# A change to a kernel

A Trainium2 kernel in Tile. Each change is traced through the code before it is run; then its result is given, and at the end why.

## The inputs

From the reference program:

~~~python
D_MODEL = 1024
BATCH = 1
SEQ = 128
DEPTH = 2
DEC_BATCH = 1
DEC_SEQ = 1024
PAST_LEN = 128
GRID_W = 64
HEAD_DIM = 64
NA_WIDTH = D_MODEL // 4
NA_HEADS = NA_WIDTH // HEAD_DIM
NA_WIN_R = 8
NA_WIN_C = 16
MLA_WIDTH = D_MODEL // 2
MLA_V = 64
MLA_HEADS = MLA_WIDTH // MLA_V
MLA_NOPE = 64
MLA_ROPE = 32
MLA_Q_RANK = 3 * D_MODEL // 8
MLA_KV_RANK = D_MODEL // 4
SGU_WIDTH = D_MODEL // 4
SGU_GROUPS = 4
SGU_CHUNK = 128
D_FF = 11 * D_MODEL // 4
CONV_W = 3
ROPE_THETA = 10000.0
EPS = 1e-6
Q_BLOCK = 128
NEG_INF = -1e30
NA_SCALE = HEAD_DIM ** -0.5
MLA_SCALE = (MLA_NOPE + MLA_ROPE) ** -0.5
PROJ_SIZES = (NA_WIDTH, NA_WIDTH, NA_WIDTH, MLA_Q_RANK, MLA_KV_RANK, MLA_ROPE, 2 * SGU_WIDTH)
IN_WIDTH = sum(PROJ_SIZES)
kernel_name = 'hybrid_na_mla_sgu_diffusion_step'
~~~

The reference program's inputs, by name, type and shape:

~~~text
x_prompt: float32 [1, 128, 1024]
x_sample: float32 [1, 1024, 1024]
cache_na_k: float32 [1, 2, 128, 4, 64]
cache_na_v: float32 [1, 2, 128, 4, 64]
cache_mla_ckv: float32 [1, 2, 128, 256]
cache_mla_krope: float32 [1, 2, 128, 32]
c: float32 [1, 1024]
c_ctx: float32 [1024]
w_mod: float32 [2, 1024, 6144]
b_mod: float32 [2, 6144]
g_mix: float32 [2, 1024]
w_in: float32 [2, 1024, 1952]
na_rpb: float32 [2, 4, 15, 31]
g_cq: float32 [2, 384]
w_uq: float32 [2, 384, 768]
g_ckv: float32 [2, 256]
w_ukv: float32 [2, 256, 1024]
g_sgu: float32 [2, 256]
w_sgu: float32 [2, 4, 128, 128]
b_sgu: float32 [2, 4, 128]
w_out: float32 [2, 1024, 1024]
g_ffn: float32 [2, 1024]
w_ffn_in: float32 [2, 1024, 5632]
ffn_conv_w: float32 [2, 3, 5632]
ffn_conv_b: float32 [2, 5632]
w_ffn_out: float32 [2, 2816, 1024]
g_final: float32 [1024]
~~~

## The kernel

This version passes the check below. Parts that the changes do not touch are left out, as marked.

~~~python
from contextlib import ExitStack
import numpy as np
import concourse.bass as bass
import concourse.tile as tile
from concourse import mybir
from concourse._compat import with_exitstack
F32 = mybir.dt.float32
F32R = mybir.dt.float32r
I32 = mybir.dt.int32
BF16 = mybir.dt.bfloat16
AF = mybir.ActivationFunctionType
ALU = mybir.AluOpType
AX = mybir.AxisListType
PSUM = bass.MemoryType.PSUM
DRAM = bass.MemoryType.DRAM
L = 2
D = 1024
T = 1152
G = 384
EPS = 1e-6
NEG = -1e30
NA_SCALE = 0.125
MLA_SCALE = float(np.float32(96.0) ** np.float32(-0.5))
FF = 22
# ... lines 25 to 33 stand in the diff
NS = 3
V_GM, V_GF, V_GCQ, V_GCKV, V_CB, V_CW, V_BM, V_GFIN = 0, 8, 16, 19, 21, 65, 197, 245
NVEC = 253
def wtiles(c):
    n = 8 * CHUNKS[c]
    per = 8 if c == LAST else {2: 8, 3: 6}[CHUNKS[c]]
# ... lines 40 to 51 left out
class WeightStream:
# ... lines 53 to 58 left out
    def _load(self, j):
        while len(self.loaded) <= j and len(self.loaded) < len(self.e):
            ap, n, kind = self.e[len(self.loaded)]
            raw = self.K.wr.tile([128, 1024], F32, tag="wraw", name="wraw")
            self.K.nc.sync.dma_start(out=raw[:, 0:n], in_=ap)
            self.loaded.append(raw)
    def _split(self, j):
        if j in self.split or j >= len(self.e) or self.e[j][2] == "raw":
            return
        self._load(j)
# ... lines 69 to 74 left out
        self.K.hilo(hl[0], hl[1], self.loaded[j][:, 0:n], pool=True)
        self.split[j] = hl
    def next(self):
        j = self.i
        self.i += 1
        self._load(j + 1)
# ... lines 81 to 83 left out
        self._load(j + 2)
        raw = self.loaded[j]
        self.loaded[j] = None
        return self.split.pop(j, None), raw
class Feat:
# ... lines 89 to 91 left out
    def _unit(self, g, k, p):
# ... lines 93 to 95 left out
        return self.s[u // 3][:, (u % 3) * G:(u % 3 + 1) * G]
    def h(self, k, g):
        return self._unit(g, k, 0)
    def l(self, k, g):
        return self._unit(g, k, 1)
class Wide:
    def __init__(self, hh, hl):
        self.hh, self.hl = hh, hl
    def h(self, k, g):
        return self.hh[k][:, g * G:(g + 1) * G]
    def l(self, k, g):
        return self.hl[k][:, g * G:(g + 1) * G]
class Kern:
    def __init__(self, ctx, tc, io):
        self.ctx, self.tc, self.nc, self.io = ctx, tc, tc.nc, io
        P = lambda name, bufs, **kw: ctx.enter_context(tc.tile_pool(name=name, bufs=bufs, **kw))
        self.cp = P("cst", 1)
# ... lines 113 to 116 left out
        self.ptp = P("pt", 2)
        self.tmp_p = P("tmp", 3)
        self.sq_p = P("sq", 2)
        self.st_p = P("st", 6)
        self.dp = P("dr", 1, space=DRAM)
# ... lines 122 to 124 left out
    def slot(self, name, dt=F32):
        return self.sp.tile([128, T], dt, tag="s", name=name)
    def tmp(self, name="tmp", dt=F32):
        return self.tmp_p.tile([128, 512], dt, tag="tmp", name=name)
    def sqt(self):
        return self.sq_p.tile([128, G], F32, tag="sq", name="sq")
    def st(self, name):
        return self.st_p.tile([128, 32], F32, tag="st", name=name)
# ... lines 133 to 139 stand in the diff
        last = len(order) - 1
        for i, k in enumerate(order):
            mm(ps, wh(k), xh(k), start=(i == 0), stop=False)
            mm(ps, wh(k), xl(k), start=False, stop=False)
# ... lines 144 to 151 stand in the diff
        self.imask = c[:, C_IM:C_IM + 10]
        self.ones = c[:, C_ON:C_ON + 3]
        self.zero = c[:, C_ON + 3:C_ON + 4]
        self.vec = [self.cp.tile([128, NVEC], F32, name=f"vec{l}") for l in range(L)]
        self.mod = [self.cp.tile([128, 48, 2], F32, name=f"mod{l}") for l in range(L)]
        self.mpart = self.cp.tile([128, 48, 2], F32, name="mpart")
        self.a1 = [self.cp.tile([128, 8, 2], F32, name=f"a1_{l}") for l in range(L)]
        self.a2 = [self.cp.tile([128, 8, 2], F32, name=f"a2_{l}") for l in range(L)]
        self.junk = self.cp.tile([128, 1024], BF16, name="junk")
# ... lines 161 to 167 stand in the diff
        for i in range(2):
            t = self.ptp.tile([128, 1024], F32, tag="pt", name="sc")
            nc.scalar.dma_start(out=t, in_=bass.AP(tensor=cc.tensor, offset=cc[i].offset, ap=[[0, 128], [1, 1024]]))
            nc.scalar.activation(out=t, in_=t, func=AF.Silu)
            self.sc.append(t)
    def mod_tile(self, l, t, conds=(0, 1), raw=None):
        nc = self.nc
        if raw is None:
            raw = self.wm.tile([128, 1024], F32, tag="wm", name="wm")
            nc.sync.dma_start(out=raw, in_=self.io["wmodT"][l, t])
        for c in conds:
            i = nc.vector.scalar_tensor_tensor(
                out=self.junk[:, 0:1024], in0=raw, scalar=1.0, in1=self.sc[c], op0=ALU.mult, op1=ALU.mult,
                accum_out=self.mpart[:, t, c:c + 1])
        return i
    def mod_finish(self, l, c0, c1, conds=(0, 1)):
        nc = self.nc
        s = slice(8 * c0, 8 * c1)
        for c in conds:
            nc.vector.tensor_tensor(out=self.mod[l][:, s, c], in0=self.mpart[:, s, c],
                                    in1=self.vec[l][:, V_BM + 8 * c0:V_BM + 8 * c1], op=ALU.add)
            for chunk, a, gcol in ((1, self.a1[l], V_GM), (4, self.a2[l], V_GF)):
                if c0 <= chunk < c1:
                    nc.vector.scalar_tensor_tensor(
                        out=a[:, :, c], in0=self.mod[l][:, 8 * chunk:8 * chunk + 8, c], scalar=1.0,
                        in1=self.vec[l][:, gcol:gcol + 8], op0=ALU.add, op1=ALU.mult)
    def m(self, l, chunk, k, cond):
        return self.mod[l][:, 8 * chunk + k, cond:cond + 1]
    @staticmethod
    def segs(g):
        return [(0, 128, 1), (128, 384, 0)] if g == 0 else [(g * G, (g + 1) * G, 0)]
    def rsqrt(self, ps, n):
        nc = self.nc
        v, y, t = self.st("rv")[:, 0:n], self.st("ry")[:, 0:n], self.st("rt")[:, 0:n]
        nc.vector.tensor_scalar(out=v, in0=ps, scalar1=EPS, scalar2=None, op0=ALU.add)
        nc.vector.tensor_scalar(out=y.bitcast(I32), in0=v.bitcast(I32), scalar1=1, scalar2=None,
                                op0=ALU.logical_shift_right)
        nc.vector.tensor_scalar(out=y.bitcast(I32), in0=y.bitcast(I32), scalar1=-1.0,
                                scalar2=float(0x5F3759DF), op0=ALU.mult, op1=ALU.add)
        for _ in range(3):
            nc.vector.tensor_tensor(out=t, in0=y, in1=y, op=ALU.mult)
# ... lines 209 to 227 stand in the diff
            t = self.sqt()
            sq(t)
            (eng or nc.gpsimd).tensor_tensor(out=self.srcs[g][0], in0=self.srcs[g][0], in1=t, op=ALU.add)
    def stats(self, srcs, onecol, ps):
        for j in range(3):
            for i, s in enumerate(srcs):
                self.nc.tensor.matmul(ps[:, j:j + 1], s[:, j * 128:(j + 1) * 128], self.ones[:, onecol:onecol + 1],
                                      start=(i == 0), stop=(i == len(srcs) - 1))
    def bcast(self, ps, y):
# ... lines 237 to 247 stand in the diff
        return self.pT.tile([128, 512], F32, tag="T", name=name)
    def obank(self, name):
        return self.pO.tile([128, 512], F32, tag="O", name=name)
    def anybank(self, name):
        self.nb += 1
        return self.sbank(name) if self.nb % 2 else self.bank(name)
    def norm_group(self, x, l, a, shc, g, f, R=None):
# ... lines 255 to 271 stand in the diff
                 lambda k: f.h(k, g), lambda k: f.l(k, g), n, order)
    def xw(self, ps, f, t, W, w, n=8):
        o = slice((t % 3) * 128, (t % 3 + 1) * 128)
        self.mm3(ps, lambda k: f.h(k, t // 3)[:, o], lambda k: f.l(k, t // 3)[:, o],
                 lambda k: W[0](k), lambda k: W[1](k), n)
    def proj(self, W, f, n=8, w=128, order=(0, 1, 2)):
        for g in order:
            ps = self.bank("pj")[:, 0:G]
            self.wx(ps, W, f, g, n, w)
            yield g, slice(g * G, (g + 1) * G), ps
    def tok_weights(self, kper, w):
        his, los = [], []
        for k0 in range(0, 8, kper):
# ... lines 285 to 291 stand in the diff
        return f(his), f(los)
    def mixer(self, l, box):
        f, norm = box.pop()
        odram = self.dp.tile([4, 128, T], F32, name=f"odram{l}")
        mix = self.sgu(l, f, odram, (1, 2, 0) if l == 0 else (0, 1, 2), norm)
        norm = None
        cq, ckv, sums = self.latents(l, f)
# ... lines 299 to 301 left out
        sums = None
# ... lines 303 to 308 left out
    def sgu(self, l, f, odram, order, norm):
        nc, io = self.nc, self.io
# ... lines 311 to 315 left out
                out=misc[64 * h:64 * h + 64, 512:768].rearrange("p (a b) -> p a b", b=128),
                in_=bass.AP(tensor=bs.tensor, offset=bs[l, h].offset, ap=[[0, 64], [256, 2], [1, 128]]))
        gs = io["gsgu"]
        nc.scalar.dma_start(out=misc[:, 768:1024],
                            in_=bass.AP(tensor=gs.tensor, offset=gs[l].offset, ap=[[0, 128], [1, 256]]))
# ... lines 321 to 342 stand in the diff
            va = vg[t // 3][:, (t % 3) * 256:(t % 3) * 256 + 256]
            nc.scalar.activation(out=va, in_=ps[:, 0:256], func=AF.Gelu_apprx_tanh)
            sq = self.tmp("vsq")
            nc.scalar.activation(out=sq[:, 0:256], in_=va, func=AF.Square, accum_out=ss[:, t:t + 1])
            if t == 0:
                nc.vector.tensor_copy(self.krtok[:, 0, :], ps[:, 256:288])
                nc.gpsimd.dma_start(out=io["nkr"][l], in_=self.krtok[:, 0, :])
            else:
                r = self.tmp("kr")
                nc.vector.tensor_tensor(out=r[:, 0:64], in0=ps[:, 256:320], in1=tabk[:, (t - 1) * 64:t * 64],
# ... lines 353 to 359 stand in the diff
        def mix():
            oc = [self.slot("oc") for _ in range(2)]
            vt = lambda t: vg[t // 3][:, (t % 3) * 256:(t % 3) * 256 + 256]
            for t in range(9):
                nc.vector.scalar_tensor_tensor(out=vt(t), in0=vt(t), scalar=y[:, t:t + 1], in1=misc[:, 768:1024],
                                               op0=ALU.mult, op1=ALU.mult)
            for t0 in range(0, 9, 3):
                for gp in range(2):
                    ps = self.bank("mx")
# ... lines 369 to 373 left out
                    mt = self.tmp("mt")
                    b = misc[:, 512 + gp * 128:512 + gp * 128 + 128].unsqueeze(1).to_broadcast([128, 3, 128])
                    r3 = lambda a: a[:, 0:G].rearrange("p (t x) -> p t x", x=128)
                    nc.vector.tensor_tensor(out=r3(mt), in0=r3(ps), in1=b, op=ALU.add)
                    cs = slice(t0 * 128, (t0 + 3) * 128)
                    nc.gpsimd.tensor_tensor(out=oc[gp][:, cs], in0=mt[:, 0:G], in1=u[gp][:, cs], op=ALU.mult)
# ... lines 380 to 382 left out
    def latents(self, l, f):
        nc = self.nc
        raws, sums = [], []
        for n in (3, 2):
            s = self.slot("ssum")
            for i in range(n):
                W, _ = self.W.next()
                r = self.slot("lat")
                for g, cs, ps in self.proj(W, f):
                    nc.vector.tensor_copy(r[:, cs], ps)
                    if i == 0:
                        nc.scalar.activation(out=s[:, cs], in_=r[:, cs], func=AF.Square)
                    else:
                        t = self.tmp("lsq")
                        nc.scalar.activation(out=t[:, 0:G], in_=r[:, cs], func=AF.Square)
                        nc.gpsimd.tensor_tensor(out=s[:, cs], in0=s[:, cs], in1=t[:, 0:G], op=ALU.add)
                raws.append(r)
                if l == 0:
                    self.mod_some(0, KN["ml"])
            sums.append(s)
        return raws[:3], raws[3:], sums
    def lat_norm(self, l, cq, ckv, sums):
        nc, vec = self.nc, self.vec[l]
        for g in range(3):
            cs = slice(g * G, (g + 1) * G)
            for raws, onecol, gcol, bank in ((ckv, 2, V_GCKV, self.obank), (cq, 1, V_GCQ, self.sbank)):
                R = self.rstd([sums[onecol - 1][:, cs]], onecol, bank("R"))
                for k, r in enumerate(raws):
                    nc.vector.scalar_tensor_tensor(out=r[:, cs], in0=r[:, cs], scalar=vec[:, gcol + k:gcol + k + 1],
                                                   in1=R, op0=ALU.mult, op1=ALU.mult)
        for k in range(2):
            nc.sync.dma_start(out=self.io["nckv"][l, k], in_=ckv[k][:, 0:128])
    def emit_T(self, u, i):
# ... lines 416 to 418 left out
        Tt = self.bank("T")
        for b, (s, pc) in enumerate(blocks):
            nc.tensor.transpose(Tt[:, b * 128:(b + 1) * 128], u["P"][s][:, pc:pc + 128], self.I)
        if i % 2 == 0:
            u["pt"] = self.ptp.tile([128, 1024], F32, tag="pt", name="PT")
        PT = u["pt"][:, (i % 2) * 512:(i % 2) * 512 + n]
        (nc.scalar.copy if u["cp"][i] == "A" else nc.vector.tensor_copy)(PT, Tt[:, 0:n])
        u["PT"][i] = PT
    def emit_PV(self, u, i):
# ... lines 428 to 431 left out
        PT = u["PT"].pop(i)
        for w, c0, n, o0, grp in u["pv"][i]:
            u["nop"][grp] += 1
            nc.tensor.matmul(u["O"][64 * grp:64 * grp + 64, o0:o0 + n], w, PT[:, c0:c0 + n],
                             start=(u["nop"][grp] == 1), stop=(u["nop"][grp] == u["tot"][grp]))
    def emit_fin(self, u):
        nc = self.nc
        O = u["O"]
        r = self.st("rr")
        nc.vector.reciprocal(r[:, 0:2], u["sm"][:, 0:2])
        for s in range(2):
            nc.tensor.matmul(O[64 * s:64 * s + 64, 256:384], r[:, s:s + 1].to_broadcast([128, 64]), self.I,
                             start=True, stop=True)
        c = self.tmp("cb")
        nc.scalar.copy(c[0:64, 0:256], O[64:128, 0:256])
        nc.vector.tensor_tensor(out=c[0:64, 0:256], in0=O[0:64, 0:256], in1=c[0:64, 0:256], op=ALU.add)
        d = u.get("dst")
        d = c[0:64, 256:512] if d is None else d
        for s in range(2):
            cs = slice(s * 128, s * 128 + 128)
            nc.vector.tensor_tensor(out=d[:, cs], in0=c[0:64, cs], in1=O[64 * s:64 * s + 64, 256:384], op=ALU.mult)
        if "dma" in u:
            nc.sync.dma_start(out=u["dma"], in_=d)
    def run_units(self, units):
        prev = None
        for u in units + [None]:
            nb = len(prev["tb"]) if prev else 0
            done_t = done_pv = 0
            def step(upto):
                nonlocal done_t, done_pv
                while done_pv < upto:
                    while done_t < min(done_pv + 4, nb):
# ... lines 464 to 467 left out
            if u:
                u["tot"] = [0, 0]
                for b in u["pv"]:
                    for *_, grp in b:
# ... lines 472 to 477 left out
            if prev:
                self.emit_fin(prev)
                for fn in prev.get("after", ()):
                    fn()
            prev = u
# ... lines 483 to 506 stand in the diff
        def head(h):
            i, hh = h // 2, h % 2
            ck = self.tmp("ck")
# ... lines 510 to 536 stand in the diff
            for j in range(2):
                ps = self.pT.tile([128, 512], F32, tag="T", name="bp")
                nc.tensor.matmul(ps[:, 0:448], self.Perm, Tr[:, j * 448:(j + 1) * 448], start=True, stop=True)
                nc.vector.tensor_tensor(out=BE[:, j * 448:(j + 1) * 448].rearrange("p (r c) -> p r c", c=64),
                                        in0=ps[:, 0:448].rearrange("p (r c) -> p r c", c=64),
                                        in1=self.cmask.unsqueeze(1).to_broadcast([128, 7, 64]), op=ALU.add)
            nc.gpsimd.memset(BI[:, 0:128], 0.0)
            nc.gpsimd.tensor_tensor(out=BI[:, 128:768].rearrange("p (r c) -> p r c", c=64),
                                    in0=BE[:, 128:768].rearrange("p (r c) -> p r c", c=64),
                                    in1=self.imask.unsqueeze(2).to_broadcast([128, 10, 64]), op=ALU.add)
            st["b", h] = (BE, BI)
        def S(h, j, u, s):
            QH, QL, KS = st[h]
            BE, BI = st["b", h]
            a = min(max(2 * j - 4, 0), 8) if j in (0, 1, 6, 7) else 2 * j - 4
            inner = 2 <= j <= 5
            nk = 5 if inner else 4
            p0, p1 = self.sbank("S"), self.sbank("S")
            base = KS[:, 0:1]
            c0 = 128 + a * 64
            kseg = bass.AP(tensor=KS.tensor, offset=base.offset, ap=[list(KS.ap[0]), [c0, 2], [1, 128]])
            qs = slice(128 + 128 * j, 256 + 128 * j)
            n1 = (nk - 1) * 128
            o = p0[:, 0:256].rearrange("p (a b) -> p a b", b=128)
            for i, Q in enumerate((QH, QL)):
                nc.tensor.matmul(o, Q[:, qs], kseg, start=(i == 0), stop=(i == 1))
            for i, Q in enumerate((QH, QL)):
                nc.tensor.matmul(p1[:, 0:n1], Q[:, qs], KS[:, c0 + 128:c0 + nk * 128], start=(i == 0), stop=(i == 1))
            P = self.slot("P")
            mx = self.st("mx")
# ... lines 567 to 572 left out
            for i, (src, b, o, n) in enumerate(parts):
                nc.vector.tensor_tensor_reduce(out=P[:, o:o + n], in0=src, in1=b, op0=ALU.add, op1=ALU.min, scale=1.0,
                                               scalar=(mx[:, i - 1:i] if i else 3e38), accum_out=mx[:, i:i + 1])
            if s == 0:
                u["sm"] = self.st("sm")
            n = 128 + nk * 128
            nc.scalar.activation(out=P[:, 0:n], in_=P[:, 0:n], func=AF.Exp, bias=mx[:, i:i + 1], scale=-1.0,
# ... lines 580 to 582 left out
        bias(0)
        Wv = [self.W.next()[0] for _ in range(2)]
        Wv = [lambda k, p=p, Wv=Wv: Wv[k // 4][p][:, k % 4 * 256:k % 4 * 256 + 256] for p in range(2)]
        V = [self.slot("V") for _ in range(3)]
        vt = lambda kt: V[kt // 4][:, (kt % 4) * 256:(kt % 4) * 256 + 256]
        nc.scalar.dma_start(out=vt(0), in_=io["cav"][l])
        for t in range(9):
            ps = self.bank("pva")[:, 0:256]
            self.xw(ps, f, t, Wv, 256)
            nc.scalar.copy(vt(t or 9), ps)
            if l == 0:
                self.mod_some(0, KN["mva"])
            if t == 0:
                nc.sync.dma_start(out=io["nv"][l], in_=vt(9))
# ... lines 597 to 621 left out
        def ctx_half(i):
            ps = self.pT.tile([128, 512], F32, tag="T", name="cS")
            for hh in range(2):
                QH, QL, _ = st[2 * i + hh]
# ... lines 626 to 654 left out
    def ctx_pv(self, n, V):
# ... lines 656 to 661 left out
        PT = self.tmp("cPT")
        nc.scalar.copy(PT[:, 0:w], Tt[:, 0:w])
        O = self.obank("cO")
        at = lambda j, o: O[64 * (j % 2):64 * (j % 2) + 64, o + (j // 2) * 128:o + (j // 2) * 128 + 128]
# ... lines 666 to 672 left out
    def mla(self, l, cq, ckv):
        nc, io = self.nc, self.io
        lo, hi = slice(0, 64), slice(64, 128)
# ... lines 676 to 724 left out
        def vprep():
            C1 = m["C1"]
            W, raw = self.W.next()
# ... lines 728 to 742 left out
    def mla_run(self, l, m):
        nc, io = self.nc, self.io
        lo, hi = slice(0, 64), slice(64, 128)
# ... lines 746 to 758 left out
        def kprep(pr):
            W, raw = self.W.next()
            ps = self.pT.tile([128, 512], F32, tag="T", name="ko")
# ... lines 762 to 775 left out
        def qprep(h):
            W, _ = self.W.next()
            QH, QL = self.slot("mqh", F32R), self.slot("mql", F32R)
# ... lines 779 to 787 left out
        def S(h, j, u, s):
            if s == 0 and u.get("pre"):
                u["pre"]()
            QH, QL = qs[h]
# ... lines 792 to 795 left out
            for b in range(3):
                o = self.sbank("S")[:, 0:G]
                cs = slice(b * G, (b + 1) * G)
# ... lines 799 to 808 left out
        def ctx_att(half):
            ps = self.pT.tile([128, 512], F32, tag="T", name="cS")
# ... lines 811 to 813 left out
            self.ctx_pv(4, lambda j: vown[:, (half * 4 + j) * 64:(half * 4 + j + 1) * 64])
            for j in range(2):
                nc.scalar.copy(ob[half * 2 + j][:, 0:128], self.ctx_o[:, j * 128:(j + 1) * 128])
        units = []
        for h in range(8):
            for p in range(4):
# ... lines 820 to 825 left out
                u = {"S": lambda u, s, h=h, p=p: S(h, 2 * p + s, u, s), "tb": tb, "pv": pv, "P": {}, "PT": {},
                     "cp": CP_MLA, "h": h, "p": p}
# ... lines 828 to 850 left out
    def out_proj(self, l, ob, odram):
        nc, io = self.nc, self.io
# ... lines 853 to 861 left out
        order = [0, 1, 6, 7, 2, 3, 4, 5]
        for k in order:
            oh[k], ol[k] = self.slot("oh", F32R), self.slot("ol", F32R)
            self.hilo(oh[k], ol[k], o[k])
            o[k] = None
        for i in range(4):
            ob[i] = None
        x = []
        for k in range(8):
# ... lines 871 to 877 stand in the diff
            self.wx(p, W, of, g, order=order)
            self.resid(x[m], p, l, 2, m, g)
            self.sq_add(m, x[m], g)
            while todo and todo[0][0] <= m and todo[0][1] <= g:
                todo.pop(0)[2]()
        todo = []
        for m in range(6):
            W, _ = self.W.next()
            for g in range(3):
                blk(m, W, g)
        W6, W7 = self.W.next()[0], self.W.next()[0]
        f = Feat(self)
        for g in range(3):
            blk(6, W6, g)
            blk(7, W7, g)
            todo.append((6, g + 1, lambda g=g: self.norm_group(x, l, self.a2[l], 3, g, f)))
        todo.pop(0)[2]()
        return x, [f]
    def resid(self, x, ps, l, chunk, m, g):
        for c0, c1, cond in self.segs(g):
            self.nc.vector.scalar_tensor_tensor(out=x[:, c0:c1], in0=ps[:, c0 - g * G:c1 - g * G],
                                                scalar=self.m(l, chunk, m, cond), in1=x[:, c0:c1],
                                                op0=ALU.mult, op1=ALU.add)
    def conv(self, l, ps, prev, ft, acc, g):
        nc, vec = self.nc, self.vec[l]
        w = lambda i: vec[:, V_CW + 44 * i + ft:V_CW + 44 * i + ft + 1]
        c = g * G
        nc.scalar.activation(out=acc[:, c:c + G], in_=ps[:, 0:G], func=AF.Identity, scale=w(1),
                             bias=vec[:, V_CB + ft:V_CB + ft + 1])
        def tap(i, p, s, d, n):
            nc.vector.scalar_tensor_tensor(out=acc[:, d:d + n], in0=p[:, s:s + n], scalar=w(i), in1=acc[:, d:d + n],
                                           op0=ALU.mult, op1=ALU.add)
        for a, b in ((0, 128), (128, G)) if g == 0 else ((0, G),):
            tap(0, ps, a, c + a + 1, b - a - 1)
            tap(2, ps, a + 1, c + a, b - a - 1)
        if g:
            tap(0, prev, G - 1, c, 1)
            tap(2, ps, 0, c - 1, 1)
    def ffn(self, l, x, box):
        nc = self.nc
        f = box.pop()
# ... lines 919 to 922 left out
        for op in SCHED:
            if op[0] == "in":
                i = op[1]
                Ws, accs, last = [None] * 2, [None] * 2, [None] * 2
                todo = [(j, g) for g in range(3) for j in range(2)] if i == 0 else \
                    [(j, g) for j in range(2) for g in range(3)]
                for j, g in todo:
                    ft = i + FF * j
                    if g == 0:
                        Ws[j], _ = self.W.next()
                        accs[j] = self.slot("acc")
                    ps = self.bank("f") if j else self.sbank("f")
                    self.wx(ps[:, 0:G], Ws[j], f, g)
                    self.conv(l, ps, last[j], ft, accs[j], g)
                    last[j] = ps
                ga, va = accs
                nc.scalar.activation(out=ga, in_=ga, func=AF.Silu)
                nc.gpsimd.tensor_tensor(out=ga, in0=ga, in1=va, op=ALU.mult)
                ah, al = self.slot("ah", F32R), self.slot("al", F32R)
                self.hilo(ah, al, ga, pool=True)
                acts[i] = (ah, al)
                if l + 1 < L:
                  with self.tc.issue_after(self.last_norm.ins):
                    while mt < 48 and mt * 22 < 48 * (i + 1):
                        self.mod_tile(l + 1, mt)
# ... lines 948 to 953 left out
            per, _ = wtiles(ci)
            af = Wide(*zip(*[acts.pop(f0 + k) for k in range(n)]))
            def blk(m, g, Ws):
                ps = self.anybank("o")
                un = lambda p: lambda k: Ws[(m * n + k) // per][p][:, (m * n + k) % per * 128:((m * n + k) % per + 1) * 128]
                self.mm3(ps[:, 0:G], un(0), un(1), lambda k: af.h(k, g), lambda k: af.l(k, g), n)
                self.resid(x[m], ps, l, 5, m, g)
            Ws = []
            if ci < LAST:
                for m in range(8):
                    if (m + 1) * n > len(Ws) * per:
                        Ws.append(self.W.next()[0])
                    for g in range(3):
                        blk(m, g, Ws)
            else:
# ... lines 969 to 975 stand in the diff
                    else:
                        self.final_group(x, g)
                for g in range(3):
                    for m in range(8):
                        blk(m, g, Ws)
                        self.sq_add(m, x[m], g)
# ... lines 982 to 989 left out
    def final_group(self, x, g):
        nc = self.nc
        R = self.rstd(self.srcs.pop(g), 0, self.obank("R"))
        cs = slice(g * G, (g + 1) * G)
        for k in range(8):
            if k % 3 == 0:
                y = self.slot("yt")
            t = y[:, k % 3 * G:(k % 3 + 1) * G]
            nc.vector.scalar_tensor_tensor(out=t, in0=x[k][:, cs], scalar=self.vec[0][:, V_GFIN + k:V_GFIN + k + 1],
                                           in1=R, op0=ALU.mult, op1=ALU.mult)
            nc.sync.dma_start(out=self.io["yT"][k, :, cs], in_=t)
    def weights(self):
        io = self.io
# ... lines 1003 to 1005 left out
        for l in range(L):
            f = io["win_f"][l]
            e += [(f[0], 1024, "hl"), (f[1], 1024, "hl")]
            for k0 in range(0, 8, 3):
                n = (min(8, k0 + 3) - k0) * 320
                e.append((io["win_v"][l, :, k0 * 320:k0 * 320 + n], n, "raw"))
# ... lines 1012 to 1014 left out
            for h in range(8):
                if h == 0:
                    e.append((io["wv"][l], 1024, "hl"))
                if h % 2 == 0:
                    e.append((io["wk"][l, h // 2], 256, "hl"))
# ... lines 1020 to 1022 left out
            for op in SCHED:
# ... lines 1024 to 1026 left out
                per, nt = wtiles(op[1])
                w = per * 128
                for _ in range(nt):
# ... lines 1030 to 1033 left out
    def mod_some(self, l, n):
        for _ in range(n):
            if self.mt < 48:
                r = self.slot("wmraw")[:, 0:1024]
                self.nc.sync.dma_start(out=r, in_=self.io["wmodT"][l, self.mt])
                self.mod_tile(l, self.mt, raw=r)
                self.mt += 1
                if self.mt == 48:
                    self.mod_finish(l, 2, 6)
    def run(self):
        nc, io = self.nc, self.io
        self.nb = 0
        self.constants()
        self.W = WeightStream(self, self.weights())
# ... lines 1048 to 1056 stand in the diff
                ps = self.sbank("ccb")
                cs = slice(j * 512, (j + 1) * 512)
                nc.tensor.matmul(ps, self.I[0:1, 0:1].to_broadcast([1, 128]), row[c][0:1, cs], start=True, stop=True)
                nc.scalar.activation(out=self.sc[c][:, cs], in_=ps, func=AF.Silu)
        row = None
        x = [self.slot("x") for _ in range(8)]
        def load_x(g):
# ... lines 1064 to 1117 stand in the diff
            x, f = self.mixer(l, f)
            f = self.ffn(l, x, f)
@with_exitstack
def hybrid_step(ctx, tc, io):
    k = Kern(ctx, tc, io)
    k.run()
# ... lines 1124 to 1130 left out
    S = np.concatenate([-sr, sr, -sc, sc], 1).astype(np.float32)
    return C, S
_SWAP = np.array(list(range(8, 16)) + list(range(0, 8)) + list(range(24, 32)) + list(range(16, 24)))
def _ktiles(w):
    K, N = w.shape
    return np.ascontiguousarray(w.reshape(K // 128, 128, N).transpose(1, 0, 2))
def _cols(v):
    return np.ascontiguousarray(v.reshape(-1, 128).T)
def _layout(a):
    d = {}
    xcat = np.concatenate([a["x_prompt"][0], a["x_sample"][0]], 0)
    d["xT"] = xcat.T.reshape(8, 128, T)
    d["wmodT"] = a["w_mod"].transpose(0, 2, 1).reshape(L, 48, 128, 1024)
    d["cc"] = np.stack([a["c"][0], a["c_ctx"]])
    d["ccT"] = d["cc"].reshape(2, 8, 128).transpose(2, 1, 0).reshape(128, 16)
    d["wsc"] = a["w_mod"][0][:, 1024:2048].reshape(8, 128, 1024)
    d["vecs"] = np.stack([np.concatenate(
# ... lines 1148 to 1160 left out
    wuq, wk, wvv, wo, wfi, wfo = [], [], [], [], [], []
    for l in range(L):
# ... lines 1163 to 1168 left out
        wk.append(np.stack([_ktiles(kv[:, 2 * p:2 * p + 2, 0:64].reshape(256, 128)).reshape(128, 256)
# ... lines 1170 to 1176 left out
        for ci, n in enumerate(CHUNKS):
            per, nt = wtiles(ci)
# ... lines 1179 to 1193 left out
    cst = np.zeros((128, NCST), np.float32)
# ... lines 1195 to 1202 left out
    ri = np.arange(10)
# ... lines 1204 to 1207 left out
    C, S = _rope_tables()
# ... lines 1209 to 1217 left out
def kernel(**inputs):
# ... lines 1219 to 1222 left out
    io = {k: nc.dram_tensor(k, v.shape, F32, kind="ExternalInput").ap() for k, v in arrays.items()}
    for k, s in _OUTS.items():
        io[k] = nc.dram_tensor(k, s, F32, kind="ExternalOutput").ap()
# ... lines 1226 to 1229 left out
    nk = r["nk"].reshape(L, 4, 64, 128).transpose(0, 3, 1, 2)
# ... lines 1231 to 1238 left out
~~~

## The check

Each version is built for the chip and then run in the instruction-level simulator with its race detector on. The run must end, and the outputs must be finite and agree with the reference within bounds. A version can fail by a data race, a semaphore race, a deadlock, NaN or inf, wrong values, a read of memory that it has not written, or a refusal by the build. The simulator fills memory that was never written with NaN and refuses most reads of bytes that still belong to an earlier tile. Tile gives a tile its slot at its first write; tiles of one tag take their slots in the order in which the code first writes them, while other ready work may be reordered; a deadlock over slots is found when the kernel is built. The race detector takes semaphore waits and drains, with what follows from them, as order. Queue order serves between TensorE's matmuls and transposes, except in the row-tile case below; on another engine it does not order a compute instruction's write after an earlier compute instruction's read, whatever the distance. It also counts as data races, when nothing orders them, two engines on one PSUM bank and 32-partition quadrant, reads included; two matmuls from different row tiles of one tiling mode into one bank and quadrant; and two Pool instructions in which different Q7 cores both read or both write the same 16 partitions, the cores being counted from each operand's start partition. A wait on an engine's compute instruction covers its earlier compute instructions. Most reads of SBUF or PSUM bytes last written under another tensor's name are refused, padding included.

## Change 1, to the kernel above

~~~diff
--- before.py
+++ after.py
@@ -25,9 +25,9 @@
 CHUNKS = [2, 2, 3, 3, 3, 3, 3, 3]
 LAST = len(CHUNKS) - 1
 AHEAD = 1
-KN = dict(mv=[2] * 9, ml=3, mq=0, mva=0, early={}, kvp=(1, 1), qp=(1, 1, 1),
+KN = dict(twp=False, wj=2, vj=(0, 0, 9), rk=1, sd={}, wk=4, ri=0, se=lambda nc, k, n: nc.gpsimd if k == 4 else nc.vector, xat=3, mv=[1] * 9, ml=2, mq=2, mva=1, early={}, kvp=(1, 1), qp=(1, 1, 1),
           after={0: "h1 b1", 1: "kv", 2: "q", 4: "h2 b2", 7: "c0 d0 d1", 8: "h3 b3 kk", 9: "kr", 12: "v", 14: "begin", 15: "c1"})
-SH_ACT, LO_DVE = (0, 2, 4, 6), (3,)
+LO_DVE = (0, 2, 4, 6)
 CP_NA, CP_MLA = "AVA", "AAAAA"
 C_I, C_P, C_CM, C_IM, C_ON = 0, 128, 256, 320, 330
 NCST = 334
@@ -133,7 +133,9 @@
     def hilo(self, hi, lo, src, pool=False):
         self.nc.scalar.copy(hi, src)
         e = self.nc.gpsimd if pool else self.nc.vector
-        e.tensor_tensor(out=lo, in0=src, in1=hi.bitcast(F32), op=ALU.subtract)
+        i = e.tensor_tensor(out=lo, in0=src, in1=hi.bitcast(F32), op=ALU.subtract)
+        if pool:
+            self.last_pool = i
     def mm3(self, ps, wh, wl, xh, xl, n, order=None):
         order = order or list(range(n))
         mm = self.nc.tensor.matmul
@@ -144,8 +146,7 @@
             mm(ps, wl(k), xh(k), start=False, stop=(i == last))
     def constants(self):
         nc, io = self.nc, self.io
-        c = self.cp.tile([128, NCST], F32, name="cst")
-        nc.sync.dma_start(out=c, in_=io["cst"])
+        c = self.cst = self.cp.tile([128, NCST], F32, name="cst")
         self.I = c[:, C_I:C_I + 128]
         self.Perm = c[:, C_P:C_P + 128]
         self.cmask = c[:, C_CM:C_CM + 64]
@@ -161,7 +162,7 @@
         self.krtok = self.cp.tile([128, 9, 32], F32, name="krtok")
     def constants2(self):
         for l in range(L):
-            self.nc.scalar.dma_start(out=self.vec[l], in_=self.io["vecs"][l])
+            self.nc.sync.dma_start(out=self.vec[l], in_=self.io["vecs"][l])
     def load_cond(self):
         nc, cc = self.nc, self.io["cc"]
         self.sc = []
@@ -209,19 +210,21 @@
             nc.vector.scalar_tensor_tensor(out=t, in0=t, scalar=-0.5, in1=v, op0=ALU.mult, op1=ALU.mult)
             self.last_rs = nc.vector.scalar_tensor_tensor(out=y, in0=t, scalar=1.5, in1=y, op0=ALU.add, op1=ALU.mult)
         return y
-    def sq_begin(self, late=None):
-        self.sumsq, self.late, self.srcs = self.slot("sumsq"), late, {}
-        self.sqx = self.slot("sqx") if late is not None else None
+    def sq_begin(self, direct):
+        self.sumsq, self.direct, self.srcs = self.slot("sumsq"), direct, {}
+        self.sqn, self.sqx = 0, None
     def sq_add(self, k, x, g, eng=None):
         nc = self.nc
         cs = slice(g * G, (g + 1) * G)
         sq = lambda o: nc.scalar.activation(out=o, in_=x[:, cs], func=AF.Square)
-        direct = (5, 6, 7) if g == self.late else ()
         if k == 0:
             self.srcs[g] = [self.sumsq[:, cs]]
             sq(self.srcs[g][0])
-        elif k in direct:
-            o = self.sqx[:, (k - 5) * G:(k - 4) * G]
+        elif k in self.direct.get(g, ()):
+            if self.sqn % 3 == 0:
+                self.sqx = self.slot("sqx")
+            o = self.sqx[:, self.sqn % 3 * G:self.sqn % 3 * G + G]
+            self.sqn += 1
             sq(o)
             self.srcs[g].append(o)
         else:
@@ -237,11 +240,12 @@
         for i in range(3):
             self.nc.tensor.matmul(ps[:, i * 128:(i + 1) * 128], y[:, i:i + 1].to_broadcast([128, 128]),
                                   self.I, start=True, stop=True)
-    def rstd(self, srcs, onecol, bank):
+    def rstd(self, srcs, onecol, bank, bcast=True):
         self.stats(srcs, onecol, bank[:, 384:387])
         y = self.rsqrt(bank[:, 384:387], 3)
-        self.bcast(bank, y)
-        return bank[:, 0:G]
+        if bcast:
+            self.bcast(bank, y)
+        return bank[:, 0:G] if bcast else (bank, y)
     def sbank(self, name):
         return self.pS.tile([128, 512], F32, tag="S", name=name)
     def bank(self, name):
@@ -255,17 +259,24 @@
         nc = self.nc
         R = self.rstd(self.srcs.pop(g), 0, self.obank("R")) if R is None else R
         for k in range(8):
-            t = self.tmp("nt")
+            t = self.tmp("nt")[:, 0:G]
+            hi, lo = f.h(k, g), f.l(k, g)
+            fused = k in LO_DVE
+            if not fused:
+                i = nc.vector.tensor_tensor(out=t, in0=x[k][:, g * G:(g + 1) * G], in1=R, op=ALU.mult)
             for c0, c1, cond in self.segs(g):
                 o = slice(c0 - g * G, c1 - g * G)
-                i = nc.vector.scalar_tensor_tensor(out=t[:, o], in0=x[k][:, c0:c1], scalar=a[:, k, cond:cond + 1],
-                                                   in1=R[:, o], op0=ALU.mult, op1=ALU.mult)
-                sh = self.m(l, shc, k, cond)
-                if k in SH_ACT:
-                    nc.scalar.activation(out=t[:, o], in_=t[:, o], func=AF.Identity, bias=sh)
+                al, sh = a[:, k, cond:cond + 1], self.m(l, shc, k, cond)
+                if fused:
+                    nc.vector.scalar_tensor_tensor(out=t[:, o], in0=x[k][:, c0:c1], scalar=al, in1=R[:, o],
+                                                   op0=ALU.mult, op1=ALU.mult)
+                    nc.scalar.activation(out=hi[:, o], in_=t[:, o], func=AF.Identity, bias=sh)
+                    i = nc.vector.scalar_tensor_tensor(out=lo[:, o], in0=t[:, o], scalar=sh, in1=hi[:, o].bitcast(F32),
+                                                       op0=ALU.add, op1=ALU.subtract)
                 else:
-                    i = nc.vector.tensor_scalar(out=t[:, o], in0=t[:, o], scalar1=sh, scalar2=None, op0=ALU.add)
-            self.hilo(f.h(k, g), f.l(k, g), t[:, 0:G], pool=k not in LO_DVE)
+                    nc.scalar.activation(out=t[:, o], in_=t[:, o], func=AF.Identity, bias=sh, scale=al)
+            if not fused:
+                self.hilo(hi, lo, t, pool=True)
         self.last_norm = i
     def wx(self, ps, W, f, g, n=8, w=128, w0=0, order=None):
         self.mm3(ps, lambda k: W[0][:, w0 + k * w:w0 + (k + 1) * w], lambda k: W[1][:, w0 + k * w:w0 + (k + 1) * w],
@@ -285,7 +296,7 @@
             n = (min(8, k0 + kper) - k0) * w
             _, raw = self.W.next()
             hi, lo = self.slot("twh", F32R), self.slot("twl", F32R)
-            self.hilo(hi[:, 0:n], lo[:, 0:n], raw[:, 0:n], pool=True)
+            self.hilo(hi[:, 0:n], lo[:, 0:n], raw[:, 0:n], pool=KN["twp"])
             his.append(hi)
             los.append(lo)
         f = lambda a: lambda k: a[k // kper][:, (k % kper) * w:(k % kper + 1) * w]
@@ -321,22 +332,9 @@
         nc.scalar.dma_start(out=tabk[:, 0:512], in_=io["tabk"])
         u = [self.slot("u") for _ in range(2)]
         Ws = [self.W.next()[0] for _ in range(2)]
-        for j, g in enumerate(order):
-            if norm:
-                norm(g)
-            if j == 2:
-                W = self.tok_weights(3, 320)
-            for i in range(2):
-                ps = self.anybank("pj")[:, 0:G]
-                self.wx(ps, Ws[i], f, g)
-                nc.scalar.activation(out=u[i][:, g * G:(g + 1) * G], in_=ps, func=AF.Gelu_apprx_tanh)
-        norm = None
-        if l == 0:
-            with self.tc.issue_after(self.last_norm.ins):
-                self.mod_some(0, 2)
         vg = [self.slot("vg") for _ in range(3)]
         ss = self.st("ss")
-        for i in range(9):
+        def vtile(i):
             t = order[i // 3] * 3 + i % 3
             ps = self.bank("pv")
             self.xw(ps[:, 0:320], f, t, W, 320)
@@ -353,7 +351,23 @@
                                         op=ALU.mult)
                 nc.gpsimd.tensor_tensor(out=self.krtok[:, t, :], in0=r[:, 0:32], in1=r[:, 32:64], op=ALU.add)
             if l == 0:
-                self.mod_some(0, KN["mv"][i])
+                if i >= 0:
+                  with self.tc.issue_after(self.last_norm.ins):
+                    self.mod_some(0, KN["mv"][i])
+        nv = 0
+        for j, g in enumerate(order):
+            if j == KN["wj"]:
+                W = self.tok_weights(3, 320)
+            for i in range(2):
+                if norm:
+                    norm(g, i)
+                ps = self.anybank("pj")[:, 0:G]
+                self.wx(ps, Ws[i], f, g)
+                nc.scalar.activation(out=u[i][:, g * G:(g + 1) * G], in_=ps, func=AF.Gelu_apprx_tanh)
+            while nv < KN["vj"][j]:
+                vtile(nv)
+                nv += 1
+        norm = None
         sm = self.st("sm")
         nc.vector.tensor_scalar(out=sm[:, 0:9], in0=ss[:, 0:9], scalar1=1.0 / 256, scalar2=None, op0=ALU.mult)
         y = self.rsqrt(sm[:, 0:9], 9)
@@ -483,24 +497,30 @@
     def na(self, l, f, odram, mla):
         nc, io = self.nc, self.io
         units = []
-        raw = {}
+        qk = {nm: self.dp.tile([4, 128, T], F32, name=f"{nm}dram{l}") for nm in "qk"}
         for nm in ("q", "k"):
             for i in range(2):
                 W, _ = self.W.next()
-                r = raw[nm, i] = self.slot(nm + "raw")
+                H, Lo = self.slot("qkh", F32R), self.slot("qkl", F32R)
                 for g, cs, ps in self.proj(W, f):
                     if nm == "k":
-                        nc.vector.tensor_copy(r[:, cs], ps)
+                        if g == 0:
+                            t = self.tmp("nk")
+                            nc.scalar.copy(t[:, 0:128], ps[:, 0:128])
+                            nc.sync.dma_start(out=io["nk"][l, i], in_=t[:, 0:128])
+                        self.hilo(H[:, cs], Lo[:, cs], ps)
                     else:
-                        nc.scalar.mul(r[:, cs], ps, -NA_SCALE)
+                        nc.scalar.mul(H[:, cs], ps, -NA_SCALE)
+                        nc.vector.scalar_tensor_tensor(out=Lo[:, cs], in0=ps, scalar=-NA_SCALE, in1=H[:, cs].bitcast(F32),
+                                                       op0=ALU.mult, op1=ALU.subtract)
+                for p, t in enumerate((H, Lo)):
+                    nc.sync.dma_start(out=qk[nm][2 * i + p], in_=t.bitcast(F32))
                 if l == 0:
                     self.mod_some(0, KN["mq"])
                 if (nm, i) in KN["early"]:
                     for z in KN["early"][nm, i]:
                         mla[z]()
-                if nm == "k":
-                    nc.sync.dma_start(out=io["nk"][l, i], in_=r[:, 0:128])
-        r = None
+        H = Lo = t = None
         kso = self.slot("kso", F32R)
         ksv = kso[:, 0:512].rearrange("p (h x) -> p h x", x=128)
         st = {}
@@ -510,27 +530,23 @@
             nc.scalar.dma_start(out=ck[:, 0:128], in_=io["cak"][l, i])
             rows = slice(64 * hh, 64 * hh + 64)
             QH, QL, KS = self.slot("QH", F32R), self.slot("QL", F32R), self.slot("KS", F32R)
-            q, k = raw["q", i][rows, :], raw["k", i][rows, :]
-            if hh:
-                raw["q", i] = raw["k", i] = None
-            for o in (0, 64):
-                nc.scalar.copy(QH[o:o + 64, :], q)
-            for o in (0, 64):
-                e = nc.gpsimd if o else nc.vector
-                e.tensor_tensor(out=QL[o:o + 64, :], in0=q, in1=QH[64 * hh:64 * hh + 64, :].bitcast(F32),
-                                op=ALU.subtract)
             other = slice(64 - 64 * hh, 128 - 64 * hh)
-            for dst_h, dst_l, src in ((KS[rows, 128:T], KS[other, 128:T], k[:, 128:T]),
-                                      (KS[rows, 0:128], KS[other, 0:128], ck[rows, 0:128]),
-                                      (ksv[rows, h, :], ksv[other, h, :], k[:, 0:128])):
-                nc.scalar.copy(dst_h, src)
-                nc.gpsimd.tensor_tensor(out=dst_l, in0=src, in1=dst_h.bitcast(F32), op=ALU.subtract)
+            for p, Q in enumerate((QH, QL)):
+                for o in (rows, other):
+                    nc.scalar.dma_start(out=Q[o, :].bitcast(F32), in_=qk["q"][2 * i + p, rows, :])
+            for p, o in enumerate((rows, other)):
+                nc.scalar.dma_start(out=KS[o, 128:T].bitcast(F32), in_=qk["k"][2 * i + p, rows, 128:T])
+                nc.scalar.dma_start(out=ksv[o, h, :].bitcast(F32), in_=qk["k"][2 * i + p, rows, 0:128])
+            nc.scalar.copy(KS[rows, 0:128], ck[rows, 0:128])
+            nc.gpsimd.tensor_tensor(out=KS[other, 0:128], in0=ck[rows, 0:128], in1=KS[rows, 0:128].bitcast(F32),
+                                    op=ALU.subtract)
             st[h] = (QH, QL, KS)
         def bias(h):
             Tr = self.wm.tile([128, 1024], F32, tag="wm", name="Tr")
             rp = io["rpbp"]
-            for half in range(2):
-                nc.gpsimd.dma_start(
+            with self.tc.issue_after(self.last_pool.ins):
+              for half in range(2):
+                  nc.gpsimd.dma_start(
                     out=Tr[64 * half:64 * half + 64, 0:896].rearrange("p (r c) -> p r c", c=64),
                     in_=bass.AP(tensor=rp.tensor, offset=rp[l, h, 1 - half].offset, ap=[[1, 64], [127, 14], [1, 64]]))
             BE, BI = self.slot("BE"), self.slot("BI")
@@ -871,7 +887,7 @@
             t = self.slot("x")
             nc.scalar.dma_start(out=t, in_=(io["xT"][k] if l == 0 else self.xdram[k]))
             x.append(t)
-        self.sq_begin(2)
+        self.sq_begin({2: (5, 6, 7)})
         of = Wide(oh, ol)
         def blk(m, W, g):
             p = self.anybank("wo")[:, 0:G]
@@ -969,7 +985,7 @@
                 f = None
                 Ws = [self.W.next()[0] for _ in range(wtiles(ci)[1])]
                 out = Feat(self)
-                self.sq_begin(2)
+                self.sq_begin({2: (5, 6, 7)})
                 def fin(g):
                     if l + 1 < L:
                         self.norm_group(x, l + 1, self.a1[l + 1], 0, g, out)
@@ -1048,9 +1064,7 @@
         row = self.slot("ccrow"), self.slot("ccrow")
         for c in range(2):
             nc.sync.dma_start(out=row[c][0:1, 0:1024], in_=io["cc"][c:c + 1, :])
-        ct = self.st("ct")
-        nc.sync.dma_start(out=ct[:, 0:16], in_=io["ccT"])
-        nc.scalar.activation(out=ct[:, 16:32], in_=ct[:, 0:16], func=AF.Silu)
+        nc.sync.dma_start(out=self.cst, in_=io["cst"])
         self.sc = [self.ptp.tile([128, 1024], F32, tag="pt", name="sc") for _ in range(2)]
         for c in range(2):
             for j in range(2):
@@ -1064,54 +1078,67 @@
             for k in range(8):
                 cs = slice(g * G, (g + 1) * G)
                 nc.sync.dma_start(out=x[k][:, cs], in_=io["xT"][k, :, cs])
-        load_x(1)
-        self.constants2()
-        self.sq_begin()
-        for k in range(8):
-            self.sq_add(k, x[k], 1, nc.vector)
         raws = []
         for t in range(8):
             r = self.slot("wmraw")[:, 0:1024]
             nc.sync.dma_start(out=r, in_=io["wmodT"][0, t])
             raws.append(r)
-        R = {1: self.rstd(self.srcs.pop(1), 0, self.bank("R"))}
-        pm = [self.sbank("pm") for _ in range(2)]
+            if t == KN["xat"]:
+                load_x(1)
+        ct = self.st("ct")
+        nc.sync.dma_start(out=ct[:, 0:16], in_=io["ccT"])
+        nc.scalar.activation(out=ct[:, 16:32], in_=ct[:, 0:16], func=AF.Silu)
+        self.sq_begin(KN["sd"])
+        for c in range(2):
+            for t in range(8):
+                last = self.mod_tile(0, t, (c,), raw=raws[t])
+        raws = None
         for k in range(8):
-            if k == 4:
-                self.W._load(1)
+            self.sq_add(k, x[k], 1)
+        pm = self.sbank("pm")
+        q4 = [slice(32 * j, 32 * j + 2) for j in range(4)]
+        for k in range(8):
             r = self.slot("wmraw")[:, 0:1024]
             nc.sync.dma_start(out=r, in_=io["wsc"][k])
-            for j in range(2):
-                nc.tensor.matmul(pm[j][0:2, :], ct[:, 16 + 2 * k:18 + 2 * k], r[:, j * 512:(j + 1) * 512],
+            for j in range(4):
+                nc.tensor.matmul(pm[q4[j], 0:256], ct[:, 16 + 2 * k:18 + 2 * k], r[:, j * 256:(j + 1) * 256],
                                  start=(k == 0), stop=(k == 7))
-        with self.tc.issue_after(self.last_rs.ins):
-            for t in range(8):
-                last = self.mod_tile(0, t, raw=raws[t])
-        raws = None
+            if k == KN["rk"]:
+                R1, y = self.rstd(self.srcs.pop(1), 0, self.bank("R"), False)
+            if k == KN["wk"]:
+                self.W._load(1)
+        self.constants2()
+        self.bcast(R1, y)
+        R = {1: R1[:, 0:G]}
+        load_x(2)
+        load_x(0)
         pt = self.obank("pmT")
-        for j in range(2):
-            row = self.tmp("mrow")
-            nc.scalar.copy(row[0:2, :], pm[j][0:2, :])
-            for i in range(4):
-                nc.tensor.transpose(pt[:, 8 * j + 2 * i:8 * j + 2 * i + 2], row[0:2, i * 128:(i + 1) * 128],
+        for j in range(4):
+            if j % 2 == 0:
+                row = self.tmp("mrow")
+            o = j % 2 * 256
+            nc.scalar.copy(row[0:2, o:o + 256], pm[q4[j], 0:256])
+            for i in range(2):
+                nc.tensor.transpose(pt[:, 4 * j + 2 * i:4 * j + 2 * i + 2], row[0:2, o + i * 128:o + (i + 1) * 128],
                                     self.I[0:2, 0:2])
         with self.tc.issue_after(last.ins):
             nc.vector.tensor_copy(self.mpart[:, 8:16, :].rearrange("p a b -> p (a b)"), pt[:, 0:16])
         self.mod_finish(0, 0, 2)
-        load_x(2)
-        load_x(0)
         self.mt = 16
         self.xdram = self.dp.tile([8, 128, T], F32, name="xdram")
         f = Feat(self)
         xs = {g: x for g in range(3)}
         x = None
-        def norm0(g, f=f):
-            x = xs.pop(g)
-            self.norm_group(x, 0, self.a1[0], 0, g, f, R.pop(g))
-            if g:
+        def norm0(g, i, f=f):
+            if i == 0:
+                x = xs.pop(g)
+                self.norm_group(x, 0, self.a1[0], 0, g, f, R.pop(g))
+                if g:
+                    n = {1: 2, 2: 0}[g]
+                    for k in range(8):
+                        self.sq_add(k, x[k], n, KN["se"](nc, k, n))
+            if i == KN["ri"] and g:
                 n = {1: 2, 2: 0}[g]
-                for k in range(8):
-                    self.sq_add(k, x[k], n, nc.vector)
                 R[n] = self.rstd(self.srcs.pop(n), 0, self.bank("R"))
         f = [(f, norm0)]
         for l in range(L):
~~~

### Trace

1. Hunks, in order.
- KN: new knobs `wj=2`, `vj=(0,0,9)`, `rk=1`, `wk=4`, `xat=3`, `ri=0`, `twp=False`; mod counts `mv=[1]*9`, `ml=2`, `mq=2`, `mva=1`; `LO_DVE=(0,2,4,6)`.
- `hilo`: records `last_pool`.
- `constants`: the `cst` DMA moves to `run`; `constants2`: `vec` loads move to the sync queue.
- `sq_begin`/`sq_add`: `direct` becomes a dict; `sqx` (tag "s") is allocated lazily.
- `rstd`: optional split of stats and `bcast`.
- `norm_group`: fused and unfused paths; touches `tmp`, `R` (PSUM), F32R `hi`/`lo`.
- `tok_weights`: the lo half moves to VectorE.
- `sgu`: `vtile` closure; `tok_weights` now precedes `norm(g=0)`.
- `na`: q/k hi and lo go through DRAM tiles `qk`; heads reload them by DMA.
- `bias`: `issue_after(last_pool)`.
- Two `sq_begin({2: (5,6,7)})` calls.
- `run`: reordered start; `pm` is one "S" bank with four quadrants; `norm0(g, i)`.

2. Moved first writes. Is `cst` read before its DMA? `nc.sync.dma_start(out=self.cst, ...)` stands before the `ccb` matmul, the first printed reader of `self.I`; `ones` is read later in `stats`. `vec` is loaded by `constants2()` after the `wsc` loop and first read in `mod_finish(0, 0, 2)`, further down; `mod_tile` reads only `raw` and `sc`. `ct[:, 16:32]` is written before the `pm` loop. `load_x(1)` runs at t=3, before `sq_add(k, x[k], 1)`; `load_x(2)` and `load_x(0)` precede `norm0`. Every read has its writer ahead of it.

3. `pm`. j=0..3 writes partitions 0:2, 32:34, 64:66, 96:98, columns 0:256 (1 KiB, one bank). At k=0 four `start=True` matmuls hit the same bank. Does the second clear the first one's bits? The Trainium skill, "PSUM — Partial Sum Buffer", states that the clear covers the bank only on the quadrants written, and that groups in different quadrants are independent. Each j owns one quadrant, so k=1..7 accumulate. All four read operands from partition 0, so there is one row tile. Is a start at 96 legal? The Trainium skill, "TensorE: Matmul & The Clock Gate", lists tile positions 0/32/64/96 and a measured 4×4 packing; it also notes a bus restriction for quadrant 3 in the weight-bus table, which leaves a small risk. `rstd` at k=1 uses `bank("R")`, tag "T", another tile.

4. Evacuation. j=0: `row[0:2, 0:256]`, transposes to `pt` columns 0:2, 2:4. j=1: `row[0:2, 256:512]`, columns 4:6, 6:8. j=3: second `row`, o=256, columns 12:14, 14:16. Column block 2j+i lands at 2(2j+i), matching `mpart[:, 8:16, :]` as (a b). Only written partitions of `pm` are read, all by ScalarE. Two `tmp` tiles of three.

5. `st` pool (6): `ct`, `rv`, `ry`, `rt` make 4 live; `y` is released by `self.bcast(R1, y)`. `ss` is declared early but first written in `vtile`, after all norms. No shortage.

6. `norm_group`. k=0 (fused): t = x·a·R; `hi` = t+sh rounded on write; `lo` = (t+sh) − hi. k=1: t = x·R, then ScalarE t·a+sh in place, then `hilo`. k=7 is unfused and sets `i` to a VectorE instruction. For g=0 the segments 0:128 and 128:384 cover G. `R` is the sole PSUM input and only VectorE reads it. The values equal the old formula.

7. `norm0`. Order (1,2,0): (1,0) pops `R[1]`, sums group 2, sets `R[2]`; (1,1) does nothing as `ri=0`; (2,0) sets `R[0]`; (0,0) pops it. `direct={}` sends k=1..7 through `sqt`; k=4 adds on GpSimd into SBUF `sumsq`, a tracked tile access over 128 partitions. With `{2:(5,6,7)}`, `sqn` 0,1,2 gives the old columns of one `sqx`.

8. `sgu`. `W` is bound at j=2 before `vtile(0..8)`, so `ss[:, 0:9]` is fully written. Do six `twh`/`twl` slots taken before `norm(0)` exhaust tag "s"? Printed holders then: x 8, Feat up to 16, u 2, tw 6, plus `misc` and `tabk` if they are slots: at most 34, falling as each `x[k]` is read for the last time. The pool size is left out. `ffn` holds x 8, f 16, acc 2 and several `ah`/`al` pairs, the same order of size; no cycle follows from the printed lines.

9. Mod count from `mt=16`: needs 32. `mv` 9, `ml` 5×2=10, `mq` 4×2=8 give mt=43; `mva` reaches 48 at t=4 of the V loop. `mod_finish(0, 2, 6)` therefore runs before `resid` reads chunk 2, and both `sc` tiles leave tag "pt" (2 slots) before any `PT` is needed.

10. `na` projections. For k, g=0: ScalarE copies `ps[:, 0:128]` to `t`, ScalarE copies `ps` to `H`, VectorE reads `ps` and `H`. Two engines on one bank? The VectorE subtract reads `H[:, cs]`, so it waits on the second ScalarE copy, which covers the first. `pool=False` keeps GpSimd off PSUM. For q the same chain runs through `nc.scalar.mul(H...)`. All three g fill 1152 columns before `dma_start(out=qk[nm][2*i+p])`; indices 0..3 are all written.

11. `head`. h=1: i=0, rows 64:128, other 0:64. `QH` halves get `qk["q"][0, rows]`, `QL` halves `[1, rows]`; `KS[rows, 128:T]` hi, `KS[other, 128:T]` lo; `ksv[·, 1, :]` likewise; columns 0:128 come from `ck`. h=3 reads indices 2, 3. The layout equals the removed code. The removed copies took only tile dependencies with them; the new DRAM read-after-write is on a pool tile, which Tile orders by the store's completion. Both sides are F32 through `.bitcast(F32)`; the Trainium skill, "DMA: Bandwidth & Descriptors", states that an F32R destination would be a cast limited to GpSimd, and the bitcast avoids that. Whether the build accepts an F32R matmul operand filled by an F32 DMA, the Trainium skill does not say. The bytes are already-rounded values.

12. `bias`. `last_pool` is set by earlier `hilo` calls with `pool=True`, among them weight splits and unfused norms. The edge points to an instruction traced earlier on the same queue; a cycle would need that instruction to wait on the bias DMAs, through an input or through a slot for its output; none of its inputs comes from them, and a slot cycle is not seen in the printed lines.

13. Weighing. No certain fault was found. Possible ones, by order met: a build refusal of the DMA-filled F32R operands or of the partition-96 output, then a slot deadlock in step 8; all rest on unprinted behaviour. The riskiest new access is the reload of `QH`, `QL`, `KS` from `qk`, closed by the earlier `nc.sync.dma_start(out=qk[nm][2 * i + p], in_=t.bitcast(F32))`. The version is expected to pass.

Verdict before the run: it passes the check (chance of passing: 55 in 100).

### Result

The version passed the check.

## Why change 1 passed

A near version failed with a data race:

~~~text
PsumBankConflict: PSUM bank conflict (core 0): PE WRITE(pmT_291) and the earlier PE WRITE(pmT_291) both use PSUM bank 7, partitions 0-31, and nothing orders them: the earlier instruction is PE instruction #44 and engine PE is only synchronized with PE instructions through #42. PSUM collision: two Tensor Engine matmuls from different row tiles (stationary operands at SBUF partitions 0 and 32, tiling mode 32x128) write the same PSUM bank quadrant (partitions 0-127 and 0-127) without ordering. The PE array runs different row tiles of one tiling mode concurrently; on trn2 this is NRT error 1004 (PSUM_COLLISION) at 4 or more fp32 columns per matmul and silently wrong sums at 1-2 columns.
[cut]
~~~

From that version to this one (the hunks that bear on the fault; 3 others are left out):

~~~diff
--- before.py
+++ after.py
@@ -1113,10 +1114,12 @@
         load_x(0)
         pt = self.obank("pmT")
-        row = self.tmp("mrow")
         for j in range(4):
-            nc.scalar.copy(row[q4[j], 0:256], pm[q4[j], 0:256])
+            if j % 2 == 0:
+                row = self.tmp("mrow")
+            o = j % 2 * 256
+            nc.scalar.copy(row[0:2, o:o + 256], pm[q4[j], 0:256])
             for i in range(2):
-                nc.tensor.transpose(pt[:, 4 * j + 2 * i:4 * j + 2 * i + 2], row[q4[j], i * 128:(i + 1) * 128],
-                                    self.I[q4[j], q4[j]])
+                nc.tensor.transpose(pt[:, 4 * j + 2 * i:4 * j + 2 * i + 2], row[0:2, o + i * 128:o + (i + 1) * 128],
+                                    self.I[0:2, 0:2])
         with self.tc.issue_after(last.ins):
             nc.vector.tensor_copy(self.mpart[:, 8:16, :].rearrange("p a b -> p (a b)"), pt[:, 0:16])
~~~

The weakest place is the evacuation of `pm` into `pt = self.obank("pmT")`. Eight transposes write that one PSUM tile at columns 0:2 up to 14:16, on the same partitions, and none waits on another.

The near version copied with `nc.scalar.copy(row[q4[j], 0:256], pm[q4[j], 0:256])` and transposed `row[q4[j], ...]` against `self.I[q4[j], q4[j]]`. The operands then started at partitions 0, 32, 64 and 96, a different row tile for each j. The message reports two PE writes of `pmT_291` into bank 7, partitions 0-31, from stationary operands at partitions 0 and 32, likely a j=0 and a j=1 transpose.

The rule comes from the message and from the Trainium skill, "PSUM — Partial Sum Buffer", which agree: matmuls from different row tiles of one tiling mode must not write one bank and quadrant without synchronisation. Disjoint columns do not help; at the two columns used here, both give silently wrong sums on trn2.

This version moves each quadrant down during the copy, `nc.scalar.copy(row[0:2, o:o + 256], pm[q4[j], 0:256])`, and transposes `row[0:2, ...]` with `self.I[0:2, 0:2]`. All eight transposes use the row tile at partition 0, where queue order serves. The earlier passing kernel was protected by the same `row[0:2, ...]` operands. The four `pm` groups write different quadrants and read different columns of `r`, but all read `ct` and `r` from partition 0.

The trace in hindsight. Step 4 decided it, but checked the columns of the `pmT` transposes and the written partitions of `pm`, not the row tile; the row-tile test was applied only to the `pm` matmuls, in step 3. Step 13 named the `qk` reload as riskiest, whereas the near failure lay in those transposes.

Step 2's "`mod_tile` reads only `raw` and `sc`" holds for the calls it covers, which pass `raw=raws[t]`; only when `raw` is None does `mod_tile` also load `io["wmodT"]`, and it never reads `vec`.

Step 8 rested on the left-out pool size and `Feat` slot count. The pass settles, for the build and simulator only, the partition-96 output, the DMA-filled F32R operands and the slot count for tag "s".

To carry over. When results are spread over PSUM quadrants and then gathered by matmuls or transposes into one PSUM tile, check the SBUF start partition of each instruction's operands. Operands starting at different multiples of 32 are different row tiles, and within one tiling mode queue order does not order their writes into one bank and quadrant.
